# Expert-block matmuls widened from 96 to 128 stationary columns, with the rounded activation parts and bias selectors laid out again in reused SBUF

A Trainium2 kernel in raw Bass, reviewed for correctness before it was run.

## The reference

~~~python
import jax, jax.numpy as jnp
from jax import lax
import numpy as np
D_MODEL = 1024
BATCH = 1
SEQ = 512
DEPTH = 1
HEAD_DIM = 64
MIX_WIDTH = D_MODEL
RWKV_WIDTH = MIX_WIDTH // 2
FOX_WIDTH = MIX_WIDTH - RWKV_WIDTH
RWKV_HEADS = RWKV_WIDTH // HEAD_DIM
FOX_HEADS = FOX_WIDTH // HEAD_DIM
DECAY_LORA = 64
AAA_LORA = 64
GATE_LORA = 128
RWKV_IN = 3 * RWKV_WIDTH + DECAY_LORA + AAA_LORA + GATE_LORA
FOX_IN = 3 * FOX_WIDTH + FOX_HEADS
IN_WIDTH = RWKV_IN + FOX_IN
RWKV_SPLITS = [RWKV_WIDTH, 2 * RWKV_WIDTH, 3 * RWKV_WIDTH,
               3 * RWKV_WIDTH + DECAY_LORA, 3 * RWKV_WIDTH + DECAY_LORA + AAA_LORA]
FOX_SPLITS = [FOX_WIDTH, 2 * FOX_WIDTH, 3 * FOX_WIDTH]
Q_BLOCK = 128
N_EXPERTS = 32
TOP_K = 4
D_FF = D_MODEL
MOE_BLOCK = 128
SWIGLU_ALPHA = 1.702
SWIGLU_LIMIT = 7.0
RMS_EPS = 1e-5
RWKV_GN_EPS = 64e-5
kernel_name = "hymba_rwkv7_fox_moe_layer"
def rms_norm(x, g, eps=RMS_EPS):
    xf = x.astype(jnp.float32)
    y = xf * lax.rsqrt(jnp.mean(xf * xf, axis=-1, keepdims=True) + eps)
    return (y * g.astype(jnp.float32)).astype(x.dtype)
def rwkv7_group(u, mu, w0, w_up, a0, a_up, g_up, k_k, k_a, r_k, ln_w, ln_b):
    B, T, _ = u.shape
    H, N = RWKV_HEADS, HEAD_DIM
    u = u.astype(jnp.float32)
    u_prev = jnp.pad(u[:, :-1], ((0, 0), (1, 0), (0, 0)))
    u = u + (u_prev - u) * mu
    r, k, v, wl, al, gl = jnp.split(u, RWKV_SPLITS, axis=-1)
    w = -jax.nn.softplus(-(w0 + jnp.tanh(wl) @ w_up)) - 0.5
    decay = jnp.exp(-jnp.exp(w))
    a = jax.nn.sigmoid(a0 + al @ a_up)
    g = jax.nn.sigmoid(gl) @ g_up
    kk = (k * k_k).reshape(B, T, H, N)
    kk = kk / jnp.maximum(jnp.sqrt(jnp.sum(kk * kk, axis=-1, keepdims=True)), 1e-12)
    k = k * (1.0 + (a - 1.0) * k_a)
    r, k, v, decay, a = (t.reshape(B, T, H, N) for t in (r, k, v, decay, a))
    def step(S, inp):
        r_t, w_t, k_t, v_t, kk_t, a_t = inp
        s_kk = jnp.einsum('bhvk,bhk->bhv', S, kk_t)
        S = (S * w_t[:, :, None, :]
             - s_kk[..., None] * (kk_t * a_t)[:, :, None, :]
             + v_t[..., None] * k_t[:, :, None, :])
        return S, jnp.einsum('bhvk,bhk->bhv', S, r_t)
    S0 = jnp.zeros((B, H, N, N), jnp.float32)
    seq_inputs = tuple(jnp.moveaxis(t, 1, 0) for t in (r, decay, k, v, kk, a))
    _, y = lax.scan(step, S0, seq_inputs)
    y = jnp.moveaxis(y, 0, 1)
    mean = jnp.mean(y, axis=-1, keepdims=True)
    var = jnp.mean(jnp.square(y - mean), axis=-1, keepdims=True)
    y = ((y - mean) * lax.rsqrt(var + RWKV_GN_EPS)).reshape(B, T, RWKV_WIDTH) * ln_w + ln_b
    bonus = jnp.sum(r * k * r_k, axis=-1, keepdims=True) * v
    return (y + bonus.reshape(B, T, RWKV_WIDTH)) * g
def fox_group(u, f_bias, out_g):
    B, T, _ = u.shape
    H, Dh = FOX_HEADS, HEAD_DIM
    q, k, v, fl = jnp.split(u.astype(jnp.float32), FOX_SPLITS, axis=-1)
    q = q.reshape(B, T, H, Dh) * (Dh ** -0.5)
    k = k.reshape(B, T, H, Dh)
    v = v.reshape(B, T, H, Dh)
    log_f = jax.nn.log_sigmoid(fl + f_bias)
    c = jnp.transpose(jnp.cumsum(log_f, axis=1), (0, 2, 1))
    key_pos = jnp.arange(T)
    def query_block(i):
        start = i * Q_BLOCK
        qb = lax.dynamic_slice_in_dim(q, start, Q_BLOCK, axis=1)
        cb = lax.dynamic_slice_in_dim(c, start, Q_BLOCK, axis=2)
        s = jnp.einsum('bqhd,bkhd->bhqk', qb, k) + cb[..., :, None] - c[..., None, :]
        q_pos = start + jnp.arange(Q_BLOCK)
        s = jnp.where(key_pos[None, :] <= q_pos[:, None], s, -jnp.inf)
        p = jax.nn.softmax(s, axis=-1)
        return jnp.einsum('bhqk,bkhd->bqhd', p, v)
    o = lax.map(query_block, jnp.arange(T // Q_BLOCK))
    o = jnp.transpose(o, (1, 0, 2, 3, 4)).reshape(B, T, H, Dh)
    o = o * lax.rsqrt(jnp.mean(o * o, axis=-1, keepdims=True) + RMS_EPS)
    return o.reshape(B, T, FOX_WIDTH) * out_g
def clamped_swiglu(h):
    glu, lin = h[..., ::2], h[..., 1::2]
    glu = jnp.minimum(glu, SWIGLU_LIMIT)
    lin = jnp.clip(lin, -SWIGLU_LIMIT, SWIGLU_LIMIT)
    return glu * jax.nn.sigmoid(SWIGLU_ALPHA * glu) * (lin + 1.0)
def moe_ffn(h, router_w, router_b, w1, b1, w2, b2):
    B, T, D = h.shape
    n_tok = B * T
    n_slots = n_tok * TOP_K
    xt = h.reshape(n_tok, D)
    logits = (xt @ router_w + router_b).astype(jnp.float32)
    top_val, top_idx = lax.top_k(logits, TOP_K)
    gates = jax.nn.softmax(top_val, axis=-1)
    flat_e = top_idx.reshape(-1)
    order = jnp.argsort(flat_e)
    sorted_e = flat_e[order]
    sorted_tok = (order // TOP_K).astype(jnp.int32)
    sorted_gate = gates.reshape(-1)[order]
    sizes = jnp.bincount(flat_e, length=N_EXPERTS).astype(jnp.int32)
    padded = (sizes + MOE_BLOCK - 1) // MOE_BLOCK * MOE_BLOCK
    starts = jnp.cumsum(sizes) - sizes
    pad_ends = jnp.cumsum(padded)
    pad_starts = pad_ends - padded
    dest = pad_starts[sorted_e] + jnp.arange(n_slots, dtype=jnp.int32) - starts[sorted_e]
    n_pad = n_slots + N_EXPERTS * MOE_BLOCK
    n_blocks = n_pad // MOE_BLOCK
    slot_tok = jnp.zeros((n_pad,), jnp.int32).at[dest].set(sorted_tok)
    slot_gate = jnp.zeros((n_pad,), jnp.float32).at[dest].set(sorted_gate)
    block_start = jnp.arange(n_blocks, dtype=jnp.int32) * MOE_BLOCK
    block_e = jnp.minimum(jnp.searchsorted(pad_ends, block_start, side='right'), N_EXPERTS - 1)
    def expert_block(args):
        tok, gate, e = args
        hid = xt[tok] @ w1[e] + b1[e]
        out = clamped_swiglu(hid) @ w2[e] + b2[e]
        return out * gate[:, None].astype(out.dtype)
    outs = lax.map(expert_block, (slot_tok.reshape(n_blocks, MOE_BLOCK),
                                  slot_gate.reshape(n_blocks, MOE_BLOCK), block_e))
    y = jnp.zeros((n_tok, D), outs.dtype).at[slot_tok].add(outs.reshape(n_pad, D))
    return y.reshape(B, T, D).astype(h.dtype)
def setup_inputs(seed: int = 0) -> dict:
    key = jax.random.key(seed)
    ks = jax.random.split(key, 25)
    L = DEPTH
    f32 = jnp.float32
    def nrm(k, shape, scale):
        return scale * jax.random.normal(k, shape, f32)
    return {
        "x": jax.random.normal(ks[0], (BATCH, SEQ, D_MODEL), f32),
        "attn_norm_g": 1.0 + nrm(ks[1], (L, D_MODEL), 0.02),
        "w_in": nrm(ks[2], (L, D_MODEL, IN_WIDTH), D_MODEL ** -0.5),
        "rwkv_mu": jax.random.uniform(ks[3], (L, RWKV_IN), f32),
        "rwkv_w0": jax.random.uniform(ks[4], (L, RWKV_WIDTH), f32, -6.0, -0.5),
        "rwkv_w_up": nrm(ks[5], (L, DECAY_LORA, RWKV_WIDTH), 0.5 * DECAY_LORA ** -0.5),
        "rwkv_a0": nrm(ks[6], (L, RWKV_WIDTH), 0.5),
        "rwkv_a_up": nrm(ks[7], (L, AAA_LORA, RWKV_WIDTH), AAA_LORA ** -0.5),
        "rwkv_g_up": nrm(ks[8], (L, GATE_LORA, RWKV_WIDTH), GATE_LORA ** -0.5),
        "rwkv_k_k": 0.85 + nrm(ks[9], (L, RWKV_WIDTH), 0.02),
        "rwkv_k_a": 1.0 + nrm(ks[10], (L, RWKV_WIDTH), 0.02),
        "rwkv_r_k": nrm(ks[11], (L, RWKV_HEADS, HEAD_DIM), 0.1),
        "rwkv_ln_w": 1.0 + nrm(ks[12], (L, RWKV_WIDTH), 0.02),
        "rwkv_ln_b": nrm(ks[13], (L, RWKV_WIDTH), 0.01),
        "fox_f_bias": jax.random.uniform(ks[14], (L, FOX_HEADS), f32, 1.0, 4.0),
        "fox_out_g": 1.0 + nrm(ks[15], (L, FOX_WIDTH), 0.02),
        "w_out": nrm(ks[16], (L, MIX_WIDTH, D_MODEL), MIX_WIDTH ** -0.5),
        "ffn_norm_g": 1.0 + nrm(ks[17], (L, D_MODEL), 0.02),
        "router_w": nrm(ks[18], (L, D_MODEL, N_EXPERTS), D_MODEL ** -0.5),
        "router_b": nrm(ks[19], (L, N_EXPERTS), 0.01),
        "expert_w1": nrm(ks[20], (L, N_EXPERTS, D_MODEL, 2 * D_FF), D_MODEL ** -0.5),
        "expert_b1": nrm(ks[21], (L, N_EXPERTS, 2 * D_FF), 0.01),
        "expert_w2": nrm(ks[22], (L, N_EXPERTS, D_FF, D_MODEL), D_FF ** -0.5),
        "expert_b2": nrm(ks[23], (L, N_EXPERTS, D_MODEL), 0.01),
        "final_norm_g": 1.0 + nrm(ks[24], (D_MODEL,), 0.02),
    }
def reference(x, attn_norm_g, w_in, rwkv_mu, rwkv_w0, rwkv_w_up, rwkv_a0, rwkv_a_up,
              rwkv_g_up, rwkv_k_k, rwkv_k_a, rwkv_r_k, rwkv_ln_w, rwkv_ln_b,
              fox_f_bias, fox_out_g, w_out, ffn_norm_g, router_w, router_b,
              expert_w1, expert_b1, expert_w2, expert_b2, final_norm_g):
    for l in range(DEPTH):
        h = rms_norm(x, attn_norm_g[l])
        u = h @ w_in[l]
        y_rwkv = rwkv7_group(u[..., :RWKV_IN], rwkv_mu[l], rwkv_w0[l], rwkv_w_up[l],
                             rwkv_a0[l], rwkv_a_up[l], rwkv_g_up[l], rwkv_k_k[l],
                             rwkv_k_a[l], rwkv_r_k[l], rwkv_ln_w[l], rwkv_ln_b[l])
        y_fox = fox_group(u[..., RWKV_IN:], fox_f_bias[l], fox_out_g[l])
        mix = jnp.concatenate([y_rwkv.astype(x.dtype), y_fox.astype(x.dtype)], axis=-1)
        x = x + mix @ w_out[l]
        x = x + moe_ffn(rms_norm(x, ffn_norm_g[l]), router_w[l], router_b[l],
                        expert_w1[l], expert_b1[l], expert_w2[l], expert_b2[l])
    return rms_norm(x, final_norm_g)
_drawn_inputs = setup_inputs
def setup_inputs(seed=0):
    import zlib
    import numpy as np
    out = dict(_drawn_inputs(seed))
    spreads = {}
    factors = {'rwkv_w_up': 2.772,
     'rwkv_k_k': 3.683,
     'rwkv_ln_w': 3.328,
     'rwkv_ln_b': 6.506,
     'expert_b1': 8.0,
     'expert_b2': 8.0,
     'final_norm_g': 2.852}
    for name, (base, spread) in spreads.items():
        noise = np.random.default_rng([zlib.crc32(name.encode()), seed]).standard_normal(out[name].shape)
        drawn = base * np.exp(spread * noise) if base else spread * noise
        out[name] = __import__('jax').numpy.asarray(drawn.astype(out[name].dtype))
    for name, factor in factors.items():
        out[name] = (out[name] * factor).astype(out[name].dtype)
    return out
~~~

## The kernel before

This version passed the check below.

Parts that the change does not touch are left out, as marked.

~~~python
import concourse.bass as bass
from concourse import mybir
from contextlib import ExitStack
import math
def hymba_layer(nc, x, attn_norm_g, w_in, mu, w0, w_up, a0, a_up, g_up, k_k, k_a, r_k, ln_w, ln_b,
                f_bias, out_g, w_out, ffn_norm_g, router_w, router_b, w1, b1, w2, b2, final_norm_g, out):
    f32 = mybir.dt.float32
    f32r = mybir.dt.float32r
    bf16 = mybir.dt.bfloat16
    i32 = mybir.dt.int32
    u32 = mybir.dt.uint32
    ALU = mybir.AluOpType
    ACT = mybir.ActivationFunctionType
    AX = mybir.AxisListType.X
    P = 128
    T, D = x.shape[1], x.shape[2]
    TT, KT = T // P, D // P
    H, N = r_k.shape[1], r_k.shape[2]
    HW = H * N
    JT = HW // P
    LORA = w_up.shape[1]
    C = P
    NC = T // C
    MID = C // 2
    FOX0 = 3 * HW + 2 * LORA + g_up.shape[1]
    E, F2 = router_w.shape[2], w1.shape[3]
    FT = F2 // 2 // P
    TOPK = 4
    NS = 96
    EXTRA = -(-T // NS) - 1
    NOVF = 22
    assert NOVF >= T * TOPK // NS and NOVF % 2 == 0
    NB = E + NOVF
    CH = 6
    CW = 512
    W1C = F2 // CW
    W1U, W2U = KT, FT // 2
    UNITS = W1U + W2U
    FIRST = UNITS - W1U
    RAW, HI, LO = 6, 4, 3
    assert UNITS % RAW == 0 and UNITS % HI == 0 and UNITS % LO == 0
    GLU_TOP = 7.0 / (1.0 + math.exp(-1.702 * 7.0))
    NPOS = NS * (EXTRA + 1)
    assert NOVF + 2 <= E - 4
    KAPPA = 0.6065306597126334
    LEVELS = 7
    LOW = 4
    DB = 1 << LOW
    ND = C // DB
    RMS_EPS, GN_EPS = 1e-5, 64e-5
    SPARE = P
    slot_tokens = nc.dram_tensor("slot_tokens", [NPOS * E, 2], i32).ap()
    diag_in = nc.dram_tensor("diag_in", [JT, ND, 2 * NC, DB, DB], f32).ap()
    diag_out = nc.dram_tensor("diag_out", [2, ND, NC * H // 2, DB, DB], f32).ap()
    h2_rows = nc.dram_tensor("h2_rows", [T + SPARE, D], f32).ap()
    x_sum = nc.dram_tensor("x_sum", [T + SPARE, D], f32).ap()
    ctx = ExitStack()
    with ctx:
        end_of = {}
        def sb(name, shape, dt=f32):
            tensor = ctx.enter_context(nc.sbuf_tensor(name, shape, dt))
            end_of[name] = nc.sbuf_base
            return tensor
        def rounded(name, owner, owner_words, first_word, shape):
            return nc.alloc_sbuf_tensor_at(name, shape, f32r, offset=end_of[owner] - 4 * (owner_words - first_word))
        def sem(name):
            return ctx.enter_context(nc.semaphore(name))
# ... lines 68 to 70 left out
        AR = sb("AR", [P, JT, NC, 2 * C])
        BK = sb("BK", [P, JT, NC, 2 * C])
# ... lines 73 to 81 left out
        G = region(slot_flat[5], 0, TT * HW).rearrange("p (t c) -> p t c", t=TT)
# ... lines 83 to 108 left out
        CT = region(slot_flat[4], JT * T, 2 * H * C).rearrange("p (q h t) -> p q h t", q=2, h=H)
        XT = region(slot_flat[2], 0, NC * H * C).rearrange("p (f q h t) -> p q f h t", f=2, q=NC, h=H // 2)
        qkf = qk[:, :, :, :].rearrange("p a j t -> p (a j t)")
        L_all = s3.rearrange("p (j m t) -> p j m t", j=JT, m=2 * NC)
        L_moved = region(hT[:, :, :].rearrange("p k t -> p (k t)"), 0, 2 * H * C)
        L_halves = [m.rearrange("p (j q g t) -> p q j g t", j=JT // 2, q=NC, g=2) for m in (region(s3, 0, 2 * H * C), L_moved)]
        fv2 = slot_flat[5]
        Lf, CTf, XTf = region(s3, 0, 2 * H * C), region(slot_flat[4], JT * T, 2 * H * C), slot_flat[2]
        def per_chunk(usual, last):
            return [usual] * (NC - 1) + [last]
        KAR = per_chunk(*(region(m, 0, H * 2 * C).rearrange("p (h t) -> p h t", h=H) for m in (qkf, CTf)))
        BR = per_chunk(*(region(m, o, H * C).rearrange("p (h t) -> p h t", h=H) for m, o in ((qkf, 2 * H * C), (Lf, 0))))
        MV = per_chunk(region(qkf, 3 * H * C + HW, HW), region(Lf, H * C + HW, HW))
# ... lines 122 to 125 left out
        U = per_chunk(region(fv2, TT * HW + 2 * HW, HW), region(XTf, HW, HW))
        sbf = shiftbuf[:, :, :].rearrange("p b t -> p (b t)")
        V = [region(sbf, HW, HW), region(sbf, 0, HW)]
        Yc = region(s3, 2 * H * C, HW)
        Yq = region(s3, 2 * H * C + HW, HW)
        ST = region(s3, 2 * H * C + 2 * HW, JT * P).rearrange("p (j v) -> p j v", j=JT)
        STc = region(s3, 2 * H * C + 3 * HW, JT * N).rearrange("p (j v) -> p j v", j=JT)
        STt = region(s3, 2 * H * C + 3 * HW + JT * N, JT * N).rearrange("p (j v) -> p j v", j=JT)
        ARf = AR[:, :, :, :].rearrange("p j c t -> p (j c t)")
        BKf = BK[:, :, :, :].rearrange("p j c t -> p (j c t)")
        hTf = hT[:, :, :].rearrange("p k t -> p (k t)")
        hrow = region(BKf, 0, 2 * D).rearrange("p (b d) -> p b d", b=2)
        h2row = region(slot_flat[3], 0, TT * D).rearrange("p (t d) -> p t d", t=TT)
        junk = region(ARf, 0, D)
        g1row = region(ARf, D, D)
        squares = region(BKf, 2 * D, D)
        xg = region(ARf, 0, 2 * D).rearrange("p (b d) -> p b d", b=2)
        act = region(ARf, 2 * D, FT * P)
        glu_t = [region(ARf, 3 * D + p * CW, CW) for p in range(2)]
        lin_t = [region(sbf, p * CW, CW) for p in range(2)]
        g2row = region(ARf, 3 * D, D)
        sig = region(BKf, 0, 2 * CW).rearrange("p (b s) -> p b s", b=2)
        BW = JT * NC * 2 * C
        x_hi, x_lo = (rounded(f"x_{nm}", "BK", BW, o, [P, KT, NS]) for nm, o in (("hi", 3 * CW), ("lo", 3 * CW + KT * NS)))
        a_hi = rounded("a_hi", "BK", BW, 3072, [P, FT, NS])
        sel = rounded("sel", "BK", BW, 3072 + FT * NS, [P, 2, NS])
        a_lo = rounded("a_lo", "hT", BW, 3 * D, [P, FT, NS])
        b1r = rounded("b1r", "qk", BW, 2 * D, [P, F2])
        raw = [slots[:, 2 + r // 2, r % 2 * 4:r % 2 * 4 + 4, :] for r in range(RAW)]
        w_hi = [rounded(f"hi{r}", "slots", CH * S4, r * S4 // 2, [P, 4, CW]) for r in range(HI)]
        w_lo = [rounded(f"lo{r}", "slots", CH * S4, (10 + r) * S4 // 2, [P, 4, CW]) for r in range(2)]
        w_lo.append(rounded("lo2", "qk", BW, 0, [P, 4, CW]))
        onehot = region(BKf, 0, TT * TOPK * E).rearrange("p (t k e) -> p t k e", t=TT, e=E)
        slotk = region(BKf, CW, TT * TOPK * E).rearrange("p (t k e) -> p t k e", t=TT, e=E)
        gatesT = rounded("gatesT", "BK", BW, 2 * CW, [3 * E, T])
        b2r = rounded("b2r", "xs", TT * D, 0, [3 * E, D])
        b2_rows = [xs[:, 1, :], xs[:, 2, :], xs[:, 3, :], region(hTf, 2048, D)]
        slot0 = region(sbf, 0, TT * NS).rearrange("p (t s) -> p t s", t=TT)
        ob = region(hTf, 0, 2 * D).rearrange("p (b d) -> p b d", b=2)
        gfin = region(hTf, 2048, D)
        outb = [region(hTf, 3072, D), region(hTf, 0, D), region(hTf, D, D), region(ARf, 2 * D, D)]
        biasrows = region(ARf, 0, F2)
        VR = {}
        vrow = 0
        for nm, src in (("g1", attn_norm_g), ("mu", mu), ("w0", w0), ("a0", a0), ("kk", k_k), ("ka", k_a),
                        ("rk", r_k), ("og", out_g), ("g2", ffn_norm_g)):
            n = 1
            for d in src.shape:
                n *= d
            VR[nm] = (vrow, n // P)
            vrow += n // P
        vec_rows = sb("vec_rows", [vrow, P])
        vecT = sb("vecT", [P, vrow + JT])
        def vec(nm, j=None):
            a, n = VR[nm]
            return vecT[:, a:a + n] if j is None else vecT[:, a + j:a + j + 1]
        one_minus_ka = vecT[:, vrow:vrow + JT]
        lnw = sb("lnw", [P, HW])
        lnb = sb("lnb", [P, HW])
        rw = sb("rw", [P, KT, E])
        rb = sb("rb", [P, E])
        expert_row = sb("expert_row", [P, E])
        fb = sb("fb", [H, 1])
        wff = sb("wff", [P, KT, H])
        ident = sb("ident", [P, P])
        blk = sb("blk", [P, P])
        OFF = (TT - 1) * P
# ... lines 193 to 195 left out
        DW = 2 * DB * DB
# ... lines 197 to 260 left out
        banks = ctx.enter_context(nc.psum_tensor("banks", [P, 8, 512], f32))
# ... lines 262 to 383 left out
        U_ORDER = [12, 13, 14, 15, 0, 1, 2, 3, 4, 5, 6, 7, 8, 9, 10, 11, 16, 17, 18, 19, 20, 21, 22, 23, 24, 25]
        L_BEHIND = [19, 21, 23, 24]
# ... lines 386 to 418 left out
        FOX_STEPS = len(units) + 6
        FOX_ALONE = 4
# ... lines 421 to 519 left out
        def _(sp):
            sp.dma_start(xs[:, 0, :], x[0, 0:P, :]).then_inc(x_in[0], 16)
            sp.dma_start(g1row, attn_norm_g.to_broadcast([P, D])).then_inc(g1_in, 16)
            for tt in range(1, TT):
                sp.dma_start(xs[:, tt, :], x[0, tt * P:(tt + 1) * P, :]).then_inc(x_in[tt], 16)
# ... lines 525 to 539 left out
            sp.dma_start(gup, g_up[0]).then_inc(small_in, 16)
            sp.dma_start(lnw[:, :], ln_w.to_broadcast([P, HW])).then_inc(small_in, 16)
            sp.dma_start(lnb[:, :], ln_b.to_broadcast([P, HW])).then_inc(small_in, 16)
            sp.dma_start(rw[:, :, :], router_w[0].rearrange("(k p) e -> p k e", p=P)).then_inc(small_in, 16)
            sp.dma_start(rb[:, :], router_b.to_broadcast([P, E])).then_inc(small_in, 16)
            sp.dma_start(fb[:, :], f_bias[0].rearrange("(h a) -> h a", a=1)).then_inc(small_in, 16)
            for n in range(2, len(U_ORDER) // 2):
# ... lines 547 to 577 left out
            for half in range(2):
# ... lines 579 to 583 left out
                else:
                    filled(sp, "XT", TT - 1, LEVELS - 1, 1)
                sp.dma_start(slots[:, half], w_out_v[:, :, half * CW:(half + 1) * CW]).then_inc(w_out_loaded[half], 16)
            filled(sp, "Y", TT - 1)
            sp.dma_start(g2row, ffn_norm_g.to_broadcast([P, D])).then_inc(g2_in, 16)
            for g in range(2):
                sp.dma_start(biasrows[g * E:(g + 1) * E, :], b1[0]).then_inc(bias_in, 16)
                for n in range(3):
                    sp.dma_start(b2_half[g][n * E:(n + 1) * E], b2[0, :, g * CW:(g + 1) * CW]).then_inc(bias_in, 16)
            filled(sp, "yT", TT - 1)
            emptied(sp, "Y", TT - 1)
# ... lines 595 to 653 left out
        def _(pool):
# ... lines 655 to 795 left out
            def gather(b, q, reused=True):
                if reused:
                    pool.wait_ge(xt_full, b)
                    pool.sem_inc(waited, 1)
                nc.gpsimd.tensor_copy(idx[:, q:q + 1], idx_all[:, bass.ds(b, 1), 0]).then_inc(idx_copied, 1)
                pool.wait_ge(idx_copied, b)
                pool.sem_inc(waited, 1)
                pool.indirect_dma_start(xg[0:NS, q, :], None, h2_rows,
                                        bass.IndirectOffsetOnAxis(ap=idx[:, q:q + 1], axis=0))\
                    .then_inc(xg_loaded[q], 16)
            def add_rows(i, q, b, first=False):
                if first and q == 0:
                    pool.wait_ge(b2_in, 16 * TT)
                    pool.wait_ge(store_done[0], 16)
                nc.gpsimd.tensor_copy(idy[:, q:q + 1], idx_all[:, bass.ds(b, 1), 0]).then_inc(idy_copied, 1)
                pool.wait_ge(idy_copied, b + 2)
                pool.wait_ge(y_scaled, b + 2)
# ... lines 813 to 829 left out
            def overflow_tokens(j, q, counted):
                nc.gpsimd.tensor_copy(ovf_col[:, q:q + 1], ovf_at[:, bass.ds(j, 1)]).then_inc(ovf_offset, 1)
                pool.wait_ge(ovf_offset, counted)
                pool.sem_inc(waited, 1)
                pool.indirect_dma_start(ovf_pair[:, q, :], None, slot_tokens,
                                        bass.IndirectOffsetOnAxis(ap=ovf_col[:, q:q + 1], axis=0)).then_inc(ovf_in, 16)
                pool.wait_ge(ovf_in, counted * 16)
                nc.gpsimd.tensor_copy(idx_all[:, bass.ds(j + E, 1), :], ovf_pair[:, q:q + 1, :]).then_inc(ovf_placed, 1)
                pool.wait_ge(ovf_placed, counted)
                pool.sem_inc(waited, 1)
# ... lines 840 to 863 left out
        def _(act):
# ... lines 865 to 877 left out
            def h_high_part(tt):
                for half in range(2):
                    filled(act, "hT", tt, half)
                    nc.scalar.copy(h_hi[:, half * 4:half * 4 + 4, tt * P:(tt + 1) * P],
                                   bank[plan[("hT", tt, half)][0]].rearrange("p (k t) -> p k t", k=4)).then_inc(h_hi_ready, 1)
            def w_in_high_part(n):
                act.wait_ge(w_in_loaded[n // 2 % 2], 16 * (n // 4 + 1))
# ... lines 885 to 913 left out
            for i, m in enumerate(U_ORDER):
# ... lines 915 to 944 left out
                if m == 3:
                    act.wait_ge(consts_ready, 3)
                    for nm, dst, bias in (("z", decay_s, "w0"), ("a", aT, "a0")):
                        for j in range(JT):
                            filled(act, nm, j)
                            nc.scalar.activation(dst[:, j, :], bank[plan[(nm, j)][0]][:, :], ACT.Sigmoid,
                                                 bias=vec(bias, j)).then_inc(free_of((nm, j)), 1)
                if m == 11:
                    for tt in range(TT):
# ... lines 954 to 1005 left out
            for st in rwkv_stages:
# ... lines 1007 to 1027 left out
                elif kind == "o":
# ... lines 1029 to 1033 left out
                    if st == ("o", 2, 1):
# ... lines 1035 to 1038 left out
                        for half in range(2):
                            nc.scalar.copy(b2r[:, half * CW:(half + 1) * CW], b2_half[half]).then_inc(b2_split, 1)
                    if st == ("o", 2, 0):
                        act.wait_ge(bias_raised, 1)
                        act.wait_ge(bias_zeroed, 1)
                        nc.scalar.copy(b1r[:, :], biasrows).then_inc(bias_split, 1)
                    if st[2] == 1:
                        emptied(act, "o", tt, 1)
# ... lines 1047 to 1071 left out
                elif kind == "yT":
                    if tt == 0:
                        act.wait_ge(ct_ready, 2 * NC * (LEVELS - LOW))
                    move(st, hT[:, 0:JT, tt * P:(tt + 1) * P], ps.rearrange("p (j t) -> p j t", j=JT))
            def x_high(b, first=False):
                act.wait_ge(xt_full, b + 2)
                nc.scalar.copy(x_hi[:, :, :].rearrange("p (b k) s -> p b k s", b=2), first_turned if first else turned)\
                    .then_inc(x_hi_ready, 1)
            def act_high(b):
                act.wait_ge(at_full, b + 1)
                nc.scalar.copy(a_hi[:, :, :].rearrange("p (b k) s -> p b k s", b=2), turned).then_inc(a_hi_ready, 1)
            def scale_rows(q, b, stores, i, n_after):
                act.wait_ge(store_done[q], stores * 16)
                wait_used(act, i, n_after)
                nc.scalar.mul(ob[0:NS, q, :].rearrange("p (h f) -> p h f", h=2), y_banks,
                              slot_gates[:, bass.ds(b, 1)]).then_inc(y_scaled, 1)
            def sigmoid(i, n, b, p):
                wait_used(act, i, n + 4 * p + 3)
# ... lines 1090 to 1145 left out
            with act.Fori(E // 2, NB // 2) as i:
                with act.If(i < npairs):
                    for q in range(2):
# ... lines 1149 to 1157 left out
                        scale_rows(q, b, i + 1, i, n + UNITS - 1)
            act.dma_start(gfin, final_norm_g.rearrange("(a d) -> a d", a=1).to_broadcast([P, D])).then_inc(gfin_in, 16)
            step(nc.scalar.activation(fst[:, 0:1], eps[:, 0:1], ACT.Sqrt))
            for tt in range(TT):
# ... lines 1162 to 1165 left out
        def _(pe):
# ... lines 1167 to 1332 left out
            for st in rwkv_stages:
# ... lines 1334 to 1474 left out
                elif kind == "lg":
# ... lines 1476 to 1478 left out
                    for k in range(KT):
                        if k == 4:
                            emptied(pe, "h2T", tt, 1)
                        ins = nc.tensor.matmul(ps[:, 0:E], hT[:, k, turned_in(tt)], rw[:, k, :],
                                               start=(k == 0), stop=(k == KT - 1))
                    end(ins, *st)
            for b in range(6):
# ... lines 1486 to 1492 left out
            def b2_product(tt):
                if tt == 0:
                    pe.wait_ge(gatesT_split, 2)
                else:
                    pe.wait_ge(b2_taken, tt)
                for half in range(2):
                    ins = nc.tensor.matmul(bank[6 + half][:, :], gatesT[:, tt * P:(tt + 1) * P],
                                           b2r[:, half * CW:(half + 1) * CW], start=True, stop=True)
                ins.then_inc(b2_full, 1)
            def x_transposes(b, q, n):
                pe.wait_ge(xg_loaded[q], n * 16 + 16 * q)
                for k in range(KT):
                    ins = nc.tensor.transpose(bank[k // 4][:, (k % 4) * NS:(k % 4 + 1) * NS],
                                              xg[0:NS, q, k * P:(k + 1) * P], ident[0:NS, 0:NS])
                ins.then_inc(xt_full, 1)
            def three_products(out, x_h, x_l, w_h, w_l, last, first=False):
                nc.tensor.matmul(out, x_h, w_l, start=first, stop=False)
                nc.tensor.matmul(out, x_h, w_h, start=False, stop=False)
                return nc.tensor.matmul(out, x_l, w_h, start=False, stop=last)
            def w1_unit(i, n, u, q):
                wait_lo(pe, i, n)
                half = u // 4
                if u % 4 == 0:
                    for c in range(2 * half, 2 * half + 2):
                        nc.tensor.matmul(bank[2 + c][0:NS, :], sel[:, q, :], b1r[:, c * CW:(c + 1) * CW], start=True, stop=False)
                for k2 in range(2):
                    k = u % 4 * 2 + k2
                    for c in range(2):
                        ins = three_products(bank[2 + 2 * half + c][0:NS, :], x_hi[:, k, :], x_lo[:, k, :],
                                             w_hi[n % HI][:, 2 * k2 + c, :], w_lo[n % LO][:, 2 * k2 + c, :], k == KT - 1)
                ins.then_inc(unit_used, 1)
            def w2_unit(i, n, j):
                wait_lo(pe, i, n)
                for k in range(2):
                    f = 2 * j + k
                    for h in range(2):
                        ins = three_products(bank[6 + h][0:NS, :], a_hi[:, f, :], a_lo[:, f, :],
                                             w_hi[n % HI][:, 2 * k + h, :], w_lo[n % LO][:, 2 * k + h, :], f == FT - 1, f == 0)
                ins.then_inc(unit_used, 1)
            def act_transposes(b):
                pe.wait_ge(act_ready, b * 2 + 2)
                for f in range(FT):
                    ins = nc.tensor.transpose(bank[f // 4][:, (f % 4) * NS:(f % 4 + 1) * NS], act[0:NS, f * P:(f + 1) * P],
                                              ident[0:NS, 0:NS])
                ins.then_inc(at_full, 1)
            def block_work(i, q, overflow=False):
                b = i * 2 + q
                pe.wait_ge(x_lo_ready, b + 1)
                pe.wait_ge(sel_set, b + 1)
                pe.wait_ge(hid_free, b * 2 - 1)
                for k in range(W1U):
                    if k == 4:
                        pe.wait_ge(hid_free, b * 2)
                        if overflow:
                            pe.wait_ge(tables_ready, 1)
                    w1_unit(i, q * UNITS + k, k, q)
                    if k == 0 and overflow:
                        pe.wait_ge(hid_free, b * 2)
# ... lines 1551 to 1619 left out
        def _(dve):
# ... lines 1621 to 1650 left out
            def split_transposed(tt):
                for half in range(2):
                    dve.wait_ge(h_hi_ready, 2 * tt + half + 1)
                    k = slice(half * 4, half * 4 + 4)
                    tensor_tensor(h_lo[:, k, tt * P:(tt + 1) * P],
                                  bank[plan[("hT", tt, half)][0]].rearrange("p (k t) -> p k t", k=4),
                                  h_hi[:, k, tt * P:(tt + 1) * P], ALU.subtract).then_inc(free_of(("hT", tt, half)), 1)
                    emptied(dve, "hT", tt, half)
                    dve.sem_inc(h_lo_ready, 1)
# ... lines 1660 to 1696 left out
            for nth, m in enumerate(rwkv_order):
# ... lines 1698 to 1730 left out
                step(tensor_tensor(dend[:, j, 0:NC - 1], dc[:, 0:NC - 1, C - 1], mid[:, j, 1:NC], ALU.add))
                tensor_tensor(ds, dc, ds, ALU.subtract).then_inc(cum_ready, 1)
                step(tensor_scalar(BK[:, j, :, 0:C], BK[:, j, :, C:2 * C], vec("kk", j), None, ALU.mult))
                tensor_tensor(AR[:, j, :, 0:C], BK[:, j, :, 0:C], BK[:, j, :, 0:C], ALU.mult).then_inc(kksq_ready, 1)
            def take_lower(j):
                dve.wait_ge(elem_done, j + 1)
# ... lines 1737 to 1743 left out
            for j in range(JT):
                A_, R_, B_, K_ = AR[:, j, :, 0:C], AR[:, j, :, C:2 * C], BK[:, j, :, 0:C], BK[:, j, :, C:2 * C]
# ... lines 1746 to 1785 left out
                if i < len(units):
                    filled(dve, "S", *units[i])
                    nc.vector.tensor_reduce(nmx[:, i:i + 1], bank[i % 2][:, 0:(units[i][0] + 1) * P], AX, ALU.max,
                                            negate=True).then_inc(negmax_ready, 1)
            def fox_turn(i):
                if 1 <= i <= len(units):
                    filled(dve, "PT", *units[i - 1])
                    if i >= 3:
                        dve.wait_ge(values_done, i - 2)
                    keys = (units[i - 1][0] + 1) * P
                    nc.vector.tensor_copy(fPT[:, (i - 1) % 2, 0:keys], bank[2][:, 0:keys])\
                        .then_inc(free_of(("PT", *units[i - 1])), 1)
                if i > H and i % H == 1:
                    finish_fox(i // H - 1)
                if i > H and i % H == 3:
                    scale_fox(i // H - 1)
            def low_part_of(i, n):
                wait_used(dve, i, n - LO)
                dve.wait_ge(hi_ready, i * (2 * UNITS) + (n + 1))
                tensor_tensor(w_lo[n % LO][:, :, :], raw[n % RAW], w_hi[n % HI][:, :, :], ALU.subtract).then_inc(lo_ready, 1)
            def set_expert(q, e):
                nc.vector.tensor_copy(sel[:, q, :].unsqueeze(2), expert_row[:, bass.ds(e, 1)].unsqueeze(1).to_broadcast([P, NS, 1]))\
                    .then_inc(sel_set, 1)
            def take_positions(tt):
                filled(dve, "pos", tt)
                ps = bank[plan[("pos", tt)][0]]
                if tt == TT - 1:
                    nc.vector.tensor_copy(cnt[:, :], ps[:, E:2 * E]).then_inc(dve_step, 1)
                    steps[0] += 1
                nc.vector.tensor_copy(pos[:, tt, :], ps[:, 0:E]).then_inc(free_of(("pos", tt)), 1)
                emptied(dve, "pos", tt)
                step(nc.vector.scalar_tensor_tensor(pos0[:, tt:tt + 1], pos[:, tt, 0:1], 1.0, Msel[:, tt, 0:1], ALU.add, ALU.mult))
                tensor_scalar(slot0[:, tt, :], iotaS[:, :], pos0[:, tt:tt + 1], None, ALU.is_equal).then_inc(slot0_ready, 1)
            def take_slots(tt):
                step(nc.vector.scalar_tensor_tensor(slotm[:, tt, :], pos[:, tt, :], float(E), iotaE[:, :], ALU.mult, ALU.add))
                step(tensor_tensor(slotk[:, tt], onehot[:, tt], slotm[:, tt].unsqueeze(1).to_broadcast([P, TOPK, E]), ALU.mult))
                dve.wait_ge(gates_ready, tt + 1)
                step(nc.vector.reciprocal(gsum[:, tt:tt + 1], gsum[:, tt:tt + 1]))
                step(nc.vector.tensor_reduce(slotf[:, tt, :], slotk[:, tt], AX, ALU.add))
                step(tensor_scalar(gates_of[:, tt, :], gate[:, tt, :], gsum[:, tt:tt + 1], None, ALU.mult))
                nc.vector.tensor_copy(sloti[:, tt, :], slotf[:, tt, :]).then_inc(slots_ready, 1)
            def dense_gates(tt):
                step(tensor_tensor(slotk[:, tt], onehot[:, tt], gates_of[:, tt].unsqueeze(2).to_broadcast([P, TOPK, E]), ALU.mult))
                step(nc.vector.tensor_reduce(all_gates[:, tt, 0, :], slotk[:, tt].rearrange("p k e -> p e k"), AX, ALU.add))
                nc.vector.tensor_copy(all_gates[:, tt, 1:3, :], all_gates[:, tt, 0:1, :].to_broadcast([P, 2, E])).then_inc(gates_set, 1)
            def parity(ap, g):
                return ap.rearrange("p (j g) t -> p j g t", g=2)[:, :, g, :]
            def four(ap):
                return ap.rearrange("p (h t) -> p h t", h=4)
            dve.wait_ge(consts_ready, 4)
            step(tensor_tensor(expert_row[:, :], ident[:, 0:E], ident[:, E:2 * E], ALU.add))
            tensor_tensor(rw[:, :, :], rw[:, :, :], vec("g2").unsqueeze(2).to_broadcast([P, KT, E]), ALU.mult).then_inc(rw_ready, 1)
            def invert_blocks(part):
                if part == 0:
                    dve.wait_ge(identity_set, 1)
                    dve.wait_ge(diag_read[1], 16)
                for s in range(DB - 1 - 3 * part, DB - 4 - 3 * part, -1):
                    rest = dprod[:, 1, 0:s * (DB - s)].rearrange("p (r c) -> p r c", r=s)
                    shape = [P, s, DB - s]
# ... lines 1845 to 1849 left out
            for st in rwkv_stages:
# ... lines 1851 to 1874 left out
                elif kind == "KAR":
# ... lines 1876 to 1879 left out
                    tensor_tensor(parity(KAR[tt][:, 4 * jj:4 * jj + 4, :], g), ps.rearrange("p (h t) -> p h t", h=2),
                                  maskSC[:, :].unsqueeze(1).to_broadcast([P, 2, 2 * C]), ALU.mult).then_inc(free_of(st), 1)
                    emptied(dve, *st)
                    dve.sem_inc(scores_masked, 1)
# ... lines 1884 to 1894 left out
                elif kind == "state":
# ... lines 1896 to 1903 left out
                    ins.then_inc(state_ready, 1)
                    step(tensor_tensor(STc, STt, dend[:, :, tt:tt + 1].to_broadcast([P, JT, N]), ALU.mult))
                elif kind == "Y":
                    filled(dve, *st)
# ... lines 1908 to 1919 left out
                elif kind == "o":
                    filled(dve, *st)
                    dve.wait_ge(x_in[tt], 32)
                    o = xs[:, tt, st[2] * CW:(st[2] + 1) * CW]
                    tensor_tensor(o, o, ps, ALU.add).then_inc(free_of(st), 1)
                    if st == ("o", TT - 1, 1):
                        emptied(dve, "o", TT - 1, 0)
                        emptied(dve, "o", TT - 1, 1)
                        tensor_tensor(h2row[:, TT - 1, :], xs[:, TT - 1, :], g2row, ALU.mult).then_inc(gain_ready, 1)
                        root(TT - 1, 1)
                        dve.sem_inc(gain_ready, 1)
                        take_slots(TT - 2)
                    if st == ("o", 2, 0):
                        dve.wait_ge(bias_in, 16 * 8)
                        tensor_scalar(biasrows[0:2 * E, 1:F2:2], biasrows[0:2 * E, 1:F2:2], 1.0, None, ALU.add)\
                            .then_inc(bias_raised, 1)
                    if st == ("o", 2, 1):
                        dve.wait_ge(bias_split, 1)
                        tensor_tensor(b1r[E:2 * E, :], biasrows[E:2 * E, :], b1r[E:2 * E, :], ALU.subtract).then_inc(bias_split, 1)
                    if st == ("o", 1, 1):
                        dve.wait_ge(g2_in, 16)
                        set_expert(0, 0)
                        set_expert(1, 1)
                    if st == ("o", 2, 1):
                        dve.wait_ge(b2_split, 2)
                        for half in range(2):
                            lo = b2r[E:2 * E, half * CW:(half + 1) * CW]
                            tensor_tensor(lo, b2_half[half][E:2 * E], lo, ALU.subtract).then_inc(b2_split, 1)
                elif kind == "h2T":
                    if st[2] == 0:
                        take_transposed("h2T", tt, 0)
                        if tt == TT - 1:
                            low_part_of(0, FIRST)
                elif kind == "pos":
                    take_positions(tt)
                    if tt < TT - 2:
                        take_slots(tt)
                elif kind == "lg":
                    if tt < TT - 1:
                        root(tt, 1)
                    filled(dve, *st)
                    nc.vector.scalar_tensor_tensor(lg[:, tt, :], ps[:, 0:E], ss[:, tt:tt + 1], rb[:, :], ALU.mult, ALU.add)\
                        .then_inc(free_of(st), 1)
                    emptied(dve, *st)
# ... lines 1964 to 1966 left out
                    step(nc.vector.tensor_copy(i8f[:, tt, :], i8[:, tt, :]))
                    step(tensor_tensor(onehot[:, tt], iotaE[:, :].unsqueeze(1).to_broadcast([P, TOPK, E]),
                                       i8f[:, tt, 0:TOPK].unsqueeze(2).to_broadcast([P, TOPK, E]), ALU.is_equal))
                    with nc.allow_low_precision(reason="zeros and ones"):
                        nc.vector.tensor_reduce(Msel[:, tt, :], onehot[:, tt].rearrange("p k e -> p e k"), AX, ALU.add)\
                            .then_inc(sel_ready, 1)
                    if tt < TT - 1:
                        normalize(tt, 1)
            def x_low(b, first=False):
                dve.wait_ge(x_hi_ready, b + 1)
                tensor_tensor(x_lo[:, :, :].rearrange("p (b k) s -> p b k s", b=2), first_turned if first else turned,
                              x_hi[:, :, :].rearrange("p (b k) s -> p b k s", b=2), ALU.subtract).then_inc(x_lo_ready, 1)
            def act_low(b):
                dve.wait_ge(a_hi_ready, b + 1)
                tensor_tensor(a_lo[:, :, :].rearrange("p (b k) s -> p b k s", b=2), turned,
                              a_hi[:, :, :].rearrange("p (b k) s -> p b k s", b=2), ALU.subtract).then_inc(a_lo_ready, 1)
            def swiglu(b, p, first=False):
                if not first:
                    dve.wait_ge(act_ready, b * 2 + (p - 1))
# ... lines 1986 to 1992 left out
                nc.vector.scalar_tensor_tensor(act[0:NS, p * 2 * CW // 2:(p + 1) * 2 * CW // 2], glu_t[p][0:NS, :], GLU_TOP,
                                               lin_t[p][0:NS, :], ALU.min, ALU.mult).then_inc(act_ready, 1)
            def block_work(i, q, e, overflow=False):
                b = i * 2 + q
                set_expert(q, e)
# ... lines 1998 to 2018 left out
                chunk, expert = ovf_of[:, 1:2], ovf_of[:, 0:1]
                step(tensor_scalar(chunk, chunk, -1.0, lane[0:E, 0:1], ALU.mult, ALU.add))
                step(tensor_scalar(chunk, chunk, 1.0, float(EXTRA), ALU.add, ALU.min))
                step(tensor_scalar(expert, expert, float(E - 1), None, ALU.min))
                step(tensor_scalar(ovf_diag[:, 0, :], ident[0:E, 0:E], chunk, None, ALU.mult))
                tensor_scalar(ovf_diag[:, 1, :], ident[0:E, 0:E], expert, None, ALU.mult).then_inc(ovf_diag_ready, 1)
            def overflow_tables():
                dve.wait_ge(ovf_full, 1)
                ps = bank[4]
                step(nc.vector.tensor_copy(blkexp[:, :], ps[:, E:2 * E]))
                step(tensor_scalar(ovf_row[:, :], ps[0:NS, 0:E], float(NS * E), lane[0:NS, 1:2], ALU.mult, ALU.add))
                step(tensor_tensor(ovf_row[:, :], ovf_row[:, :], ps[0:NS, E:2 * E], ALU.add))
                step(nc.vector.tensor_copy(ovf_at[:, :], ovf_row[:, :]))
                pair_no = extra[:, 0:NOVF // 2]
                step(tensor_scalar(pair_no, iotaO[:, 0:NOVF // 2], 2.0, ovf_end[:, E - 1:E], ALU.mult, ALU.is_lt))
                step(nc.vector.tensor_reduce(pairs_f[:, 0:1], pair_no, AX, ALU.add))
                step(tensor_scalar(pairs_f[:, 1:2], pairs_f[:, 0:1], float(E // 2), None, ALU.add))
                step(nc.vector.tensor_copy(pairs_i[:, :], pairs_f[:, 1:2]))
                dve.sem_inc(tables_ready, 1)
            take_slots(TT - 1)
            x_low(0, True)
            for k in range(1, W1U):
                low_part_of(0, FIRST + k)
                if k == 3:
                    for tt in range(TT):
                        dense_gates(tt)
            wait_used(dve, 0, FIRST + 3)
            swiglu(0, 0, True)
            for u in range(2):
                low_part_of(0, UNITS + u)
            wait_used(dve, 0, UNITS - 1)
            swiglu(0, 1, True)
            x_low(1)
            for u in range(2, UNITS):
                low_part_of(0, UNITS + u)
                if u == 4:
                    dve.wait_ge(gatesT_split, 1)
                    lo = gatesT[2 * E:3 * E, :]
                    tensor_tensor(lo, bank[6][2 * E:3 * E, :], lo, ALU.subtract).then_inc(gatesT_split, 1)
                if u == 5:
                    act_low(0)
                    wait_used(dve, 0, UNITS + 3)
                    swiglu(1, 0)
# ... lines 2062 to 2104 left out
_INS = ['x', 'attn_norm_g', 'w_in', 'rwkv_mu', 'rwkv_w0', 'rwkv_w_up', 'rwkv_a0', 'rwkv_a_up', 'rwkv_g_up',
        'rwkv_k_k', 'rwkv_k_a', 'rwkv_r_k', 'rwkv_ln_w', 'rwkv_ln_b', 'fox_f_bias', 'fox_out_g', 'w_out',
        'ffn_norm_g', 'router_w', 'router_b', 'expert_w1', 'expert_b1', 'expert_w2', 'expert_b2', 'final_norm_g']
_OUTS = [((1, 512, 1024), 'float32')]
def kernel(**inputs):
# ... lines 2110 to 2115 left out
    for name in _INS:
        a = _np.ascontiguousarray(inputs[name])
        arrays[f"in_{name}_dram"] = a
        args.append(nc.dram_tensor(f"in_{name}_dram", a.shape, _mybir.dt.from_np(a.dtype), kind="ExternalInput").ap())
    for i, (shape, dtype) in enumerate(_OUTS):
        dt = _mybir.dt.from_np(_np.dtype(dtype))
        args.append(nc.dram_tensor(f"out_{i}_dram", shape, dt, kind="ExternalOutput").ap())
# ... lines 2123 to 2127 left out
~~~

## The change

The MoE blocks hold 96 tokens, so every stationary operand of the float32r matmuls of both expert layers had 96 columns. The change gives each float32r matmul of both expert layers a full 128-column stationary window, so that weight loads take the full-width form. Each window runs 32 columns into the following slice, or into a small pad after the last slice. The extra results land in PSUM rows 96 to 127, which nobody evacuates. The selectors become two 128-column tensors; the second sits in `hT`, so its first fill moves to after the router has finished with `hT`.

~~~diff
--- before.py
+++ after.py
@@ -145,12 +145,20 @@
         lin_t = [region(sbf, p * CW, CW) for p in range(2)]
         g2row = region(ARf, 3 * D, D)
         sig = region(BKf, 0, 2 * CW).rearrange("p (b s) -> p b s", b=2)
         BW = JT * NC * 2 * C
-        x_hi, x_lo = (rounded(f"x_{nm}", "BK", BW, o, [P, KT, NS]) for nm, o in (("hi", 3 * CW), ("lo", 3 * CW + KT * NS)))
-        a_hi = rounded("a_hi", "BK", BW, 3072, [P, FT, NS])
-        sel = rounded("sel", "BK", BW, 3072 + FT * NS, [P, 2, NS])
-        a_lo = rounded("a_lo", "hT", BW, 3 * D, [P, FT, NS])
+        OVER = P - NS
+        x_parts = rounded("x_parts", "BK", BW, 3 * CW, [P, 2 * KT * NS + OVER])
+        a_parts = [rounded("a_hi", "BK", BW, 3 * CW + 2 * KT * NS + OVER, [P, FT * NS + OVER]),
+                   rounded("a_lo", "hT", BW, 3 * D, [P, FT * NS + OVER])]
+        sel = [rounded("sel0", "BK", BW, 3 * CW + 2 * KT * NS + FT * NS + 2 * OVER, [P, P]),
+               rounded("sel1", "hT", BW, 3 * D + FT * NS + OVER, [P, P])]
+        x_hi, x_lo = (x_parts[:, o:o + KT * NS].rearrange("p (k s) -> p k s", s=NS) for o in (0, KT * NS))
+        a_hi, a_lo = (t[:, 0:FT * NS].rearrange("p (k s) -> p k s", s=NS) for t in a_parts)
+        def x_columns(part, k):
+            return x_parts[:, (part * KT + k) * NS:(part * KT + k) * NS + P]
+        def a_columns(part, f):
+            return a_parts[part][:, f * NS:f * NS + P]
         b1r = rounded("b1r", "qk", BW, 2 * D, [P, F2])
         raw = [slots[:, 2 + r // 2, r % 2 * 4:r % 2 * 4 + 4, :] for r in range(RAW)]
         w_hi = [rounded(f"hi{r}", "slots", CH * S4, r * S4 // 2, [P, 4, CW]) for r in range(HI)]
         w_lo = [rounded(f"lo{r}", "slots", CH * S4, (10 + r) * S4 // 2, [P, 4, CW]) for r in range(2)]
@@ -1513,21 +1521,21 @@
                 wait_lo(pe, i, n)
                 half = u // 4
                 if u % 4 == 0:
                     for c in range(2 * half, 2 * half + 2):
-                        nc.tensor.matmul(bank[2 + c][0:NS, :], sel[:, q, :], b1r[:, c * CW:(c + 1) * CW], start=True, stop=False)
+                        nc.tensor.matmul(bank[2 + c], sel[q][:, :], b1r[:, c * CW:(c + 1) * CW], start=True, stop=False)
                 for k2 in range(2):
                     k = u % 4 * 2 + k2
                     for c in range(2):
-                        ins = three_products(bank[2 + 2 * half + c][0:NS, :], x_hi[:, k, :], x_lo[:, k, :],
+                        ins = three_products(bank[2 + 2 * half + c], x_columns(0, k), x_columns(1, k),
                                              w_hi[n % HI][:, 2 * k2 + c, :], w_lo[n % LO][:, 2 * k2 + c, :], k == KT - 1)
                 ins.then_inc(unit_used, 1)
             def w2_unit(i, n, j):
                 wait_lo(pe, i, n)
                 for k in range(2):
                     f = 2 * j + k
                     for h in range(2):
-                        ins = three_products(bank[6 + h][0:NS, :], a_hi[:, f, :], a_lo[:, f, :],
+                        ins = three_products(bank[6 + h], a_columns(0, f), a_columns(1, f),
                                              w_hi[n % HI][:, 2 * k + h, :], w_lo[n % LO][:, 2 * k + h, :], f == FT - 1, f == 0)
                 ins.then_inc(unit_used, 1)
             def act_transposes(b):
                 pe.wait_ge(act_ready, b * 2 + 2)
@@ -1803,9 +1811,9 @@
                 wait_used(dve, i, n - LO)
                 dve.wait_ge(hi_ready, i * (2 * UNITS) + (n + 1))
                 tensor_tensor(w_lo[n % LO][:, :, :], raw[n % RAW], w_hi[n % HI][:, :, :], ALU.subtract).then_inc(lo_ready, 1)
             def set_expert(q, e):
-                nc.vector.tensor_copy(sel[:, q, :].unsqueeze(2), expert_row[:, bass.ds(e, 1)].unsqueeze(1).to_broadcast([P, NS, 1]))\
+                nc.vector.tensor_copy(sel[q][:, :].unsqueeze(2), expert_row[:, bass.ds(e, 1)].unsqueeze(1).to_broadcast([P, P, 1]))\
                     .then_inc(sel_set, 1)
             def take_positions(tt):
                 filled(dve, "pos", tt)
                 ps = bank[plan[("pos", tt)][0]]
@@ -1938,9 +1946,8 @@
                         tensor_tensor(b1r[E:2 * E, :], biasrows[E:2 * E, :], b1r[E:2 * E, :], ALU.subtract).then_inc(bias_split, 1)
                     if st == ("o", 1, 1):
                         dve.wait_ge(g2_in, 16)
                         set_expert(0, 0)
-                        set_expert(1, 1)
                     if st == ("o", 2, 1):
                         dve.wait_ge(b2_split, 2)
                         for half in range(2):
                             lo = b2r[E:2 * E, half * CW:(half + 1) * CW]
@@ -2036,8 +2043,9 @@
                 step(nc.vector.tensor_copy(pairs_i[:, :], pairs_f[:, 1:2]))
                 dve.sem_inc(tables_ready, 1)
             take_slots(TT - 1)
             x_low(0, True)
+            set_expert(1, 1)
             for k in range(1, W1U):
                 low_part_of(0, FIRST + k)
                 if k == 3:
                     for tt in range(TT):
~~~

## The check

The check is the build for the chip, then a run in the instruction-level simulator with its race detector on. The run must end, and the outputs must be finite and agree with the reference within bounds. The ways it can end:

A. it passes
B. a data race: two accesses to the same memory (SBUF, PSUM or DRAM) that nothing orders, a PSUM bank conflict among them
C. a semaphore race: a wait that different increments can meet, or an increment or clear that is not ordered with a wait and can change what the wait sees
D. deadlock or hang: instructions wait on each other for ever, whether the build finds the cycle, the simulator stops, or the run times out
E. NaN or inf turns up in an output or on the way
F. wrong values: finite, but they differ from the reference by more than the check allows
G. a read of memory that was never written or still holds another tile's data, or an access out of bounds
H. the build refuses the kernel: no space, an operand or instruction that the hardware rules do not allow, or a check of the builder such as low-precision accumulation
I. the chip stops the program with an error

## The review, before the run

**Layout.** KT = FT = 8, NS = 96, OVER = 32, and `BK` and `hT` hold 4096 words each.
- In `BK`, `x_parts` takes 1536–3104, `a_hi` 3104–3904 and `sel0` 3904–4032.
- In `hT`, `a_lo` takes 3072–3872 and `sel1` 3872–4000.
- The last windows end exactly at each tensor's end: `x_columns(1, 7)` covers 1440–1568 of 1568, and `a_columns(part, 7)` covers 672–800 of 800.
- The neighbours are clear: `gatesT` ends at 1536, `sig` at 1024, and `ob` and `gfin` in `hT` end at 3072.

**Pads.** No instruction writes the three pads through their new names.
- The `BK` pads (3072–3104 and 3872–3904) lie in the `0:C` half of `BK[:, 3]`. The RWKV phase fills that half on all 128 partitions, for example with `tensor_scalar(BK[:, j, :, 0:C], ...)`.
- The `hT` pad (3840–3872) lies in `hT[:, 7]`, which holds transposed activations read by the `lg` matmuls.
- These bytes are therefore written. Even a decay factor of about exp(0.61·64) ≈ 1e17 leaves finite sums.
- A stationary column affects only its own output row, so pad values reach only rows 96–127. The visible transposes and `scale_rows` use `0:NS`.

**Windows that cross slices.** `x_columns(0, 7)` reads the first 32 columns of `x_lo`. PE passes `pe.wait_ge(x_lo_ready, b + 1)` before any w1 unit, so those are this block's values. `x_low` follows `x_hi_ready`. Both parts were already read up to the last w1 matmul, so the read lifetime does not grow. `a_hi` and `a_lo` are each written by one whole-tensor instruction.

**`sel1` in `hT`.** Words 3872–4000 belong to `hT[:, 7]`, tokens 288–416, which the `o` and `lg` matmuls may read. Leaving the fill at `("o", 1, 1)` would have overwritten operands of later `o` matmuls. It now follows `take_slots(TT - 1)` and `x_low(0, True)`. By then DVE has passed `filled(dve, *st)` for the last `lg`, and PE took that only after `emptied(pe, "h2T", tt, 1)`. Both the writes and the reads of `hT` are behind it.

**`sel_set` counts.** The first fill gives 1 and the moved fill gives 2. PE needs `b + 1`: 1 for block 0 and 2 for block 1. Nothing leading to `x_low(0, True)` needs the second count, so no cycle appears. Later fills come from DVE `block_work` and from the overflow loop, in the same order. `sel1` is refilled two blocks after its last use, as before.

**End of the kernel.** `outb[0]` covers `hT` 3072–4096 and now also covers `sel1`. With two fills ahead, the `set_expert` in DVE `block_work` appears to serve its own block, so no fill is left over. `outb[0]` already had to follow the last `a_lo` reads in w2, which come later than that block's selector use.

**PSUM.** The matmuls now also write the fourth quadrant of banks 2–7. The Trainium skill's page on PSUM makes bank × quadrant the unit of conflict.
- The visible earlier readers of these banks that reach rows 96–127 (for example `ps[:, 0:E]` and the `blkexp` copy in the overflow tables) cover all rows in one instruction, so the old waits for rows 0–95 cover the new rows.
- Overflow reads of bank 4 are still held by `pe.wait_ge(tables_ready, 1)` at `k == 4`.
- The selector matmul opens all 128 rows with `start=True`, and w2 does so at `f == 0`. No accumulate lands on an unopened row.

**Build rules.** Output `[128, 512]` is one bank. A 128-column float32r stationary operand was already used by `b2_product`. `x_hi` and the others are now APs, and the slice and rearrange calls on them work the same way. The `set_expert` broadcast `[P, P, 1]` matches `sel[q][:, :].unsqueeze(2)`.

**Least trusted place.** The pads reach a float32r matmul without having been written as float32r. A rule that traced rounding by address would object. The visible writers of the named tensors do produce float32r. An omitted alias of the end of `hT` is the second risk.

A 83%, B 5%, C 1%, D 1%, E 2%, F 2%, G 2%, H 4%, I 0%

Forecast: A

## The result

The version read memory that it had not written, or went out of bounds.

~~~text
RuntimeError: Attempt to read data for sbuf tensor x_parts_55 (id: 19) accessed memory that's potentially conflicting with
  - BK (line 61, 
~~~

## The repair

A later version passed the same check. Against the failing version:

~~~diff
--- before.py
+++ after.py
@@ -1940,18 +1940,20 @@
                     if st == ("o", 2, 0):
                         dve.wait_ge(bias_in, 16 * 8)
                         tensor_scalar(biasrows[0:2 * E, 1:F2:2], biasrows[0:2 * E, 1:F2:2], 1.0, None, ALU.add)\
                             .then_inc(bias_raised, 1)
                     if st == ("o", 2, 1):
                         dve.wait_ge(bias_split, 1)
                         tensor_tensor(b1r[E:2 * E, :], biasrows[E:2 * E, :], b1r[E:2 * E, :], ALU.subtract).then_inc(bias_split, 1)
                     if st == ("o", 1, 1):
                         dve.wait_ge(g2_in, 16)
+                        step(nc.vector.memset(x_parts[:, 2 * KT * NS:].bitcast(f32), 0.0))
+                        step(nc.vector.memset(a_parts[0][:, FT * NS:].bitcast(f32), 0.0))
                         set_expert(0, 0)
                     if st == ("o", 2, 1):
                         dve.wait_ge(b2_split, 2)
                         for half in range(2):
                             lo = b2r[E:2 * E, half * CW:(half + 1) * CW]
                             tensor_tensor(lo, b2_half[half][E:2 * E], lo, ALU.subtract).then_inc(b2_split, 1)
                 elif kind == "h2T":
                     if st[2] == 0:
                         take_transposed("h2T", tt, 0)
@@ -2038,18 +2040,19 @@
                 step(nc.vector.tensor_copy(ovf_at[:, :], ovf_row[:, :]))
                 pair_no = extra[:, 0:NOVF // 2]
                 step(tensor_scalar(pair_no, iotaO[:, 0:NOVF // 2], 2.0, ovf_end[:, E - 1:E], ALU.mult, ALU.is_lt))
                 step(nc.vector.tensor_reduce(pairs_f[:, 0:1], pair_no, AX, ALU.add))
                 step(tensor_scalar(pairs_f[:, 1:2], pairs_f[:, 0:1], float(E // 2), None, ALU.add))
                 step(nc.vector.tensor_copy(pairs_i[:, :], pairs_f[:, 1:2]))
                 dve.sem_inc(tables_ready, 1)
             take_slots(TT - 1)
             x_low(0, True)
+            step(nc.vector.memset(a_parts[1][:, FT * NS:].bitcast(f32), 0.0))
             set_expert(1, 1)
             for k in range(1, W1U):
                 low_part_of(0, FIRST + k)
                 if k == 3:
                     for tt in range(TT):
                         dense_gates(tt)
             wait_used(dve, 0, FIRST + 3)
             swiglu(0, 0, True)
             for u in range(2):
~~~

## Which parts matter

Each of these was run through the same check:

- only the part of the repair at lines 1949 to 1949 (from `set_expert(0, 0)`) of the failing version: read memory that it had not written, or went out of bounds ("RuntimeError: Attempt to read data for sbuf tensor a_lo_57 (id: 21) accessed memory that's potentially conflicting with /   - hT (line 61, ")
- only the part of the repair at lines 2047 to 2047 (from `set_expert(1, 1)`) of the failing version: read memory that it had not written, or went out of bounds, as before

## Why

**The fault.** Three 32-column pads are read through new tensors, and nothing ever writes them through those tensors. The change allocates `x_parts` with `2 * KT * NS + OVER` = 1568 columns, and `a_hi` and `a_lo` with `FT * NS + OVER` = 800 columns. The writers stop at the old widths. `x_hi` and `x_lo` fill columns 0–1536 of `x_parts`, and `a_hi` and `a_lo` fill 0–768 of their tensors.

**Which reads reach the pads.** `x_columns(part, k)` starts at `(part * KT + k) * NS` and spans 128 columns.
- `x_columns(0, 7)` covers 672–800. That runs into `x_lo`, which is in the same tensor and written.
- `x_columns(1, 6)` covers 1344–1472, which is safe.
- `x_columns(1, 7)` covers 1440–1568, so its last 32 columns are pad.
- `a_columns(0, 7)` and `a_columns(1, 7)` cover 672–800 and read 32 pad columns each.

In `w1_unit`, k = 7 comes at `u % 4 == 3` with `k2 == 1`, and `x_l` is the operand of the last of `three_products`. This is the first read past the written part.

**Why the tool stops.** `x_parts` comes from `rounded`, which places a separate tensor over `BK` with `alloc_sbuf_tensor_at`. The pad is at words 3072–3104 of `BK` and, by the message, still belonged to `BK`. The simulator refuses this matmul's read of bytes that still belong to an earlier tensor. This is the message: `x_parts_55` "accessed memory that's potentially conflicting with" `BK (line 61, `. Line 61 is the `nc.sbuf_tensor` call inside `sb`. The message is cut off before any address. That the read is the k = 7 window therefore rests on the arithmetic.

**The repair.** Three memsets through the new tensors fill the three pads with 0.0:
- `x_parts[:, 2 * KT * NS:]` and `a_parts[0][:, FT * NS:]` at `("o", 1, 1)`;
- `a_parts[1][:, FT * NS:]` just before `set_expert(1, 1)`.

The runs of parts agree. With only the first two memsets, the failure moves to `a_lo_57` against `hT`. For f = 7, `three_products` reads `a_hi` before `a_lo`, so reaching `a_lo` shows that the `x_parts` and `a_hi` pads no longer offend. With only the third memset, the check fails in the same class; its message is not repeated. Both parts are needed. The two lines of the first part were not run separately.

**Placement.** The `BK` pads start at word 3072, just past `squares`, and at 3872. They are filled where the previous version already filled `sel` at the end of `BK`. The `hT` pad is words 3840–3872, which is `hT[:, 7]`, tokens 256–288. The `lg` matmuls read `hT[:, k, turned_in(tt)]`, and neither `turned_in` nor the stage order is printed. A memset there at `("o", 1, 1)` could destroy router operands, or be overwritten by a later write of `hT` (not run).

**Cure or silence.** Each byte now has a writer in the tensor that reads it, so the objection is met rather than avoided. The results that matter do not depend on the value. Pad columns feed only output rows 96–127, which already hold products of neighbouring slices in the other windows. The visible readers use `0:NS`.

The new selector tensors, the moved `set_expert(1, 1)` and the 128-row PSUM outputs are not what the messages name; the repair leaves them unchanged.

## On a chip

Probably only the checker objects: the matmul is `lhsT.T @ rhs` (the Trainium skill, "TensorE: Matmul & The Clock Gate"), so a stale stationary column reaches only its own output row, and the visible code reads rows `0:NS`. Nothing shown says how the chip treats unrounded leftover bytes in a float32r operand, and no chip run is shown.

## The review in hindsight

The review found the exact place and then closed it wrongly. It wrote "No instruction writes the three pads through their new names", and went on to "These bytes are therefore written", because the RWKV phase fills `BK` and the transposes fill `hT`. That assumed, unchecked, that a write under the old tensor's name serves a read under the new one.

The code shows the difference. `region(...)`, whose definition is not printed, is handed an existing tensor and by its uses makes views of it, while `rounded` calls `alloc_sbuf_tensor_at` and makes a separate tensor over the same address. For these matmul operands the simulator refuses bytes that still belong to an earlier tensor. In the visible code, `x_hi`, `x_lo`, `a_hi`, `a_lo` and the selectors were each filled through their own tensor before use. The pads were the one exception.

The review's own figures, a window ending at column 1568 and a pad starting at `BK` word 3072 (column 1536 of `x_parts`), put unwritten columns in the window, and way G of the check names memory that "still holds another tile's data". Its "least trusted place" was the right bytes, but the worry was put on float32r rounding, and G was given 2%. Its argument that pad values reach only rows 96–127 bears on the values, and it is no answer to an ownership check.

## What to carry to other kernels

When an operand window is widened past the data into padding, compare its last column with the last column that any instruction writes through that same tensor. Where a second tensor is allocated over an older one's address, a write under the old name does not count as a write of the new tensor for the simulator. Fill the pad through the new tensor, and only once the old tensor's readers and writers of those bytes are done; check too that the new reader waits for the fill. That the padded results are never used does not exempt the read.
